# A change to a kernel

A Trainium2 kernel in Tile. Each change is traced through the code before it is run; then its result is given, and at the end why.

## The inputs

From the reference program:

~~~python
D_MODEL = 2048
BATCH = 1
SEQ = 256
DEPTH = 2
N_MIXERS = 3
D_FF = 4 * D_MODEL
NORM_EPS = 1e-6
ROPE_THETA = 500000.0
ROPE_FRACTION = 4
NEG_INF = -1e30
NSA_HEAD_DIM = 128
NSA_HEADS = D_MODEL // NSA_HEAD_DIM
NSA_KV_GROUPS = 4
NSA_CMP_BLOCK = 32
NSA_CMP_STRIDE = 16
NSA_SEL_BLOCK = 64
NSA_TOP_N = 16
NSA_WINDOW = 512
NSA_WIN_BLOCK = 128
NSA_QUERY_CHUNK = 64
NSA_FORCE_BONUS = 1e4
NSA_IN = (NSA_HEADS + 6 * NSA_KV_GROUPS) * NSA_HEAD_DIM + 3 * NSA_HEADS
GLA_HEADS = 4
GLA_KEY_DIM = D_MODEL // 2 // GLA_HEADS
GLA_VAL_DIM = D_MODEL // GLA_HEADS
GLA_GATE_RANK = 16
GLA_TAU = 16.0
GLA_CHUNK = 64
GLA_IN = GLA_HEADS * (2 * GLA_KEY_DIM + 2 * GLA_VAL_DIM) + GLA_GATE_RANK
SWA_HEAD_DIM = 64
SWA_HEADS = D_MODEL // SWA_HEAD_DIM
SWA_KV_HEADS = 4
SWA_WINDOW = 128
SWA_BLOCK = 128
SWA_IN = (SWA_HEADS + 2 * SWA_KV_HEADS) * SWA_HEAD_DIM
N_A = (DEPTH + N_MIXERS - 1) // N_MIXERS
N_B = (DEPTH + N_MIXERS - 2) // N_MIXERS
N_C = DEPTH // N_MIXERS
def setup_inputs(seed: int = 0) -> dict:
    key = jax.random.key(seed)
    keys = iter(jax.random.split(key, 32))
    def normal(shape, scale):
        return scale * jax.random.normal(next(keys), shape, jnp.float32)
    def gain(shape):
        return jnp.ones(shape, jnp.float32) + normal(shape, 0.05)
    nd = NSA_HEAD_DIM
    return {
        "x": normal((BATCH, SEQ, D_MODEL), 1.0),
        "norm_mix": gain((DEPTH, D_MODEL)),
        "norm_mlp": gain((DEPTH, D_MODEL)),
        "mlp_w_up": normal((DEPTH, D_MODEL, D_FF), D_MODEL ** -0.5),
        "mlp_w_down": normal((DEPTH, D_FF, D_MODEL), D_FF ** -0.5),
        "nsa_w_in": normal((N_A, D_MODEL, NSA_IN), D_MODEL ** -0.5),
        "nsa_w_out": normal((N_A, NSA_HEADS * nd, D_MODEL), (NSA_HEADS * nd) ** -0.5),
        "nsa_q_norm": gain((N_A, nd)),
        "nsa_k_norm": gain((N_A, 3, nd)),
        "nsa_cmp_pe": normal((N_A, 2, NSA_CMP_BLOCK, nd), 0.1),
        "nsa_cmp_w1": normal((N_A, 2, NSA_CMP_BLOCK * nd, nd), (NSA_CMP_BLOCK * nd) ** -0.5),
        "nsa_cmp_w2": normal((N_A, 2, nd, nd), nd ** -0.5),
        "gla_w_in": normal((N_B, D_MODEL, GLA_IN), D_MODEL ** -0.5),
        "gla_w_gate_up": normal((N_B, GLA_GATE_RANK, GLA_HEADS * GLA_KEY_DIM), GLA_GATE_RANK ** -0.5),
        "gla_b_gate": normal((N_B, GLA_HEADS * GLA_KEY_DIM), 0.01),
        "gla_o_norm": gain((N_B, GLA_VAL_DIM)),
        "gla_w_out": normal((N_B, GLA_HEADS * GLA_VAL_DIM, D_MODEL), (GLA_HEADS * GLA_VAL_DIM) ** -0.5),
        "swa_w_in": normal((N_C, D_MODEL, SWA_IN), D_MODEL ** -0.5),
        "swa_w_out": normal((N_C, SWA_HEADS * SWA_HEAD_DIM, D_MODEL), (SWA_HEADS * SWA_HEAD_DIM) ** -0.5),
        "swa_q_norm": gain((N_C, SWA_HEAD_DIM)),
        "swa_k_norm": gain((N_C, SWA_HEAD_DIM)),
        "swa_sinks": normal((N_C, SWA_HEADS), 0.5),
    }
def setup_inputs(seed=0):
    import zlib
    import numpy as np
    out = dict(_drawn_inputs(seed))
    spreads = {}
    factors = {'nsa_q_norm': 5.045, 'nsa_k_norm': 5.561, 'gla_b_gate': 8.0, 'gla_o_norm': 3.089}
    for name, (base, spread) in spreads.items():
        noise = np.random.default_rng([zlib.crc32(name.encode()), seed]).standard_normal(out[name].shape)
        drawn = base * np.exp(spread * noise) if base else spread * noise
        out[name] = __import__('jax').numpy.asarray(drawn.astype(out[name].dtype))
    for name, factor in factors.items():
        out[name] = (out[name] * factor).astype(out[name].dtype)
    return out
~~~

## The kernel

This version passes the check below. Parts that the changes do not touch are left out, as marked.

~~~python
import math
from contextlib import ExitStack
import numpy as np
import concourse.bass as bass
import concourse.tile as tile
from concourse import mybir
from concourse._compat import with_exitstack
F32 = mybir.dt.float32
F32R = mybir.dt.float32r
U8 = mybir.dt.uint8
AF = mybir.ActivationFunctionType
ALU = mybir.AluOpType
AX = mybir.AxisListType
P = 128
T = 256
NT = 2
D = 2048
KT = 16
NB = 4
DFF = 8192
EPS = 1e-6
NEG = -1e30
SCALE = P ** -0.5
GELU_C = math.sqrt(2.0 / math.pi)
class Plan:
    MARGIN = 250.0
    def __init__(self):
        self.t = {"pe": 0.0, "act": 0.0, "dve": 0.0, "pool": 0.0}
        self.done = {}
        self.slots = {}
        self.held = {}
        self.streams = []
    def key(self, ap):
        return ap.tensor.name
    def ready(self, *aps):
        return max([self.done.get(self.key(x), 0.0) for x in aps], default=0.0) + self.MARGIN
    def run(self, eng, cost, outs, ins):
        t = max([self.t[eng], self.t["pe"]] + [self.done.get(self.key(x), 0.0) + 60.0 for x in ins
                                               if x is not None and not isinstance(x, (int, float))])
        if eng == "pe":
            t = max([self.t["pe"]] + [self.done.get(self.key(x), 0.0) + 60.0 for x in ins])
        self.t[eng] = t + cost
        for o in outs:
            self.done[self.key(o)] = self.t[eng]
        return self.t[eng]
    def pool(self, tag, n):
        self.slots[tag] = [0.0] * n
    def can(self, needs):
        return all(sum(f <= self.t["pe"] for f in self.slots[tag]) >= n for tag, n in needs.items())
    def take(self, tag, ap):
        s = self.slots[tag]
        i = min(range(len(s)), key=lambda j: s[j])
        assert s[i] < 1e12, tag
        s[i] = 1e13
        self.held[self.key(ap)] = (tag, i)
    def give(self, ap, t=None):
        tag, i = self.held.pop(self.key(ap))
        self.slots[tag][i] = (self.t["pe"] if t is None else t) + 100.0
    def spawn(self, gen):
        s = {"gen": gen, "ready": 0.0, "need": {}, "done": False}
        self.streams.append(s)
        self._step(s)
        return s
    def _step(self, s):
        try:
            r = next(s["gen"])
            s["ready"], s["need"] = r if isinstance(r, tuple) else (r, {})
        except StopIteration:
            s["done"] = True
            self.streams.remove(s)
    def tick(self, slack=2500.0):
        taken = set()
        for s in list(self.streams):
            if max(self.t["act"], self.t["dve"]) > self.t["pe"] + slack:
                return
            if s["ready"] <= self.t["pe"]:
                if not (taken & set(s["need"])) and self.can(s["need"]):
                    self._step(s)
                else:
                    taken |= {tag for tag, n in s["need"].items() if not self.can({tag: n})}
    def drain(self, s):
        while not s["done"]:
            before = [(id(q), q["ready"], q["need"]) for q in self.streams]
            self.tick(1e9)
            if before == [(id(q), q["ready"], q["need"]) for q in self.streams]:
                self.t["pe"] += 50.0
                self.stuck = getattr(self, "stuck", 0) + 1
                assert self.stuck < 40000, [(q["gen"].__name__, q["gen"].gi_frame.f_lineno, q["ready"] - self.t["pe"], q["need"]) for q in self.streams] + [(k, v) for k, v in self.slots.items()]
    def wait(self, needs):
        while not all(sum(f < 1e12 for f in self.slots[tag]) >= n for tag, n in needs.items()):
            self.tick(1e9)
            self.t["pe"] += 50.0
            self.stuck = getattr(self, "stuck", 0) + 1
            assert self.stuck < 40000, (needs, [(q["gen"].__name__, q["gen"].gi_frame.f_lineno, q["ready"] - self.t["pe"], q["need"]) for q in self.streams] + [(k, v) for k, v in self.slots.items()])
@with_exitstack
def trunk_kernel(ctx: ExitStack, tc: tile.TileContext, a: dict, out: bass.AP):
    nc = tc.nc
    PS = bass.MemoryType.PSUM
    ctx.enter_context(tc.manual_schedule())
    W = Plan()
    uid = [0]
    def nm(s):
        uid[0] += 1
        return f"{s}_{uid[0]}"
    const = ctx.enter_context(tc.tile_pool(name="const", bufs=1))
    xpool = ctx.enter_context(tc.tile_pool(name="xpool", bufs=1))
    opool = ctx.enter_context(tc.tile_pool(name="opool", bufs=7))
    wraw = ctx.enter_context(tc.tile_pool(name="wraw", bufs=3))
    wsp = ctx.enter_context(tc.tile_pool(name="wsp", bufs=3))
    small = ctx.enter_context(tc.tile_pool(name="small", bufs=2))
    zpool = ctx.enter_context(tc.tile_pool(name="zpool", bufs=1))
    pacc = ctx.enter_context(tc.tile_pool(name="pacc", bufs=4, space=PS))
    paux = ctx.enter_context(tc.tile_pool(name="paux", bufs=4, space=PS))
    W.pool("aux", 4)
    W.pool("acc", 4)
    W.pool("op", 7)
    def free(ap):
        n = 1
        for d in ap.shape[1:]:
            n *= d
        return n
    def in_psum(ap):
        return W.key(ap).startswith("ps")
    def mm(dst, lhsT, rhs, **kw):
        n = free(rhs)
        if lhsT.dtype == F32R:
            c = n / 2.4 + 3 if n >= 128 else 107.0
        else:
            c = max(4 * n / 2.4 + 3, 214.0)
        W.run("pe", c, [dst], [lhsT, rhs])
        nc.tensor.matmul(dst, lhsT, rhs, skip_group_check=True, **kw)
    def transpose(dst, src, idn):
        W.run("pe", 56.0 if src.dtype == F32R else 110.0, [dst], [src])
        nc.tensor.transpose(dst, src, idn)
    def act(dst, src, func, bias=None, scale=None, acc=None):
        c = free(src) * 0.833 + (60 if in_psum(src) else 100)
        kw = {}
        outs = [dst]
        ins = [src]
        for k, v in (("bias", bias), ("scale", scale)):
            if v is not None:
                kw[k] = v
                if not isinstance(v, float):
                    c += 95
                    ins.append(v)
        if acc is not None:
            kw["accum_out"] = acc
            outs.append(acc)
            c += 95
        W.run("act", c, outs, ins)
        nc.scalar.activation(dst, src, func, **kw)
    def copy(dst, src):
        W.run("act", free(src) * 0.833 + (60 if in_psum(src) else 100), [dst], [src])
        nc.scalar.copy(dst, src)
    def tt(dst, x, y, op):
        W.run("dve", free(dst) * 1.042 + 75, [dst], [x, y])
        nc.vector.tensor_tensor(dst, x, y, op=op)
    def stt(dst, x, s, y, op0, op1):
        W.run("dve", free(dst) * 1.042 + 75, [dst], [x, s, y])
        nc.vector.scalar_tensor_tensor(dst, x, s, y, op0=op0, op1=op1)
    def ts(dst, x, s1, s2, op0, op1=None):
        W.run("dve", free(dst) * (1.042 if in_psum(x) else 0.53) + 100, [dst], [x, s1, s2])
        if op1 is None:
            nc.vector.tensor_scalar(dst, x, s1, None, op0=op0)
        else:
            nc.vector.tensor_scalar(dst, x, s1, s2, op0=op0, op1=op1)
    def vcopy(dst, src):
        W.run("dve", free(dst) * (1.042 if in_psum(src) else 0.53) + 75, [dst], [src])
        nc.vector.tensor_copy(dst, src)
    def reduce(dst, src, op, negate=False):
        W.run("dve", free(src) * 1.042 + 75, [dst], [src])
        nc.vector.tensor_reduce(dst, src, axis=AX.X, op=op, negate=negate)
    def recip(dst, src):
        W.run("dve", free(dst) * 8.3 + 75, [dst], [src])
        nc.vector.reciprocal(dst, src)
    def rpow(dst, src):
        W.run("pool", 2000.0, [dst], [src])
        nc.gpsimd.tensor_tensor(dst, src, mhalf[:src.shape[0], :free(src)], op=ALU.pow)
    def evac_split(hi, lo, src, scale):
        act(hi, src, AF.Copy, scale=scale)
        stt(lo, src, scale, hi.bitcast(F32), ALU.mult, ALU.subtract)
    def aux(shape, dtype=F32):
        t = paux.tile(shape, dtype, tag="aux", name=nm("psx"))
        W.take("aux", t)
        return t
    def acc():
        W.wait({"acc": 2})
        r = []
        for _ in range(NT):
            t = pacc.tile([P, 512], F32, tag="acc", name=nm("psa"))
            W.take("acc", t)
            r.append(t)
        return r
    def give(*aps):
        for x in aps:
            W.give(x, max(W.t["act"], W.t["dve"], W.t["pe"]))
    def slotted(pool, tag, n):
        W.pool(tag, n)
        def alloc(shape, dtype=F32):
            t = pool.tile(list(shape), dtype, tag=tag, name=nm(tag), bufs=n)
            W.take(tag, t)
            return t
        return alloc
    def operand():
        W.wait({"op": 1})
        t = opool.tile([P, 4, 2, T], F32R, tag="op", name=nm("op"))
        W.take("op", t)
        return t
    cid = const.tile([P, P + 4 * KT], F32, name="cid")
    nc.sync.dma_start(cid, a["cid"])
    ident = cid[:, 0:P]
    gains = cid[:, P:].rearrange("p (w k) -> p w k", k=KT)
    mhalf = const.tile([P, 8], F32, name="mhalf")
    nc.gpsimd.memset(mhalf, -0.5)
    xs = [xpool.tile([P, NT, 512], F32, name=f"xs{n}") for n in range(NB)]
    class Weights:
        AHEAD = 2
        def __init__(self, units):
            self.units = units
            self.raws = {}
            self.parts = {}
            self.loaded = 0
            self.cut = 0
            self.used = 0
        def load(self):
# ... lines 226 to 229 left out
            raw = wraw.tile([P, 2048], F32, tag="raw", name=nm("raw"))
            if m is None and i < 2:
                for h in range(2):
                    nc.sync.dma_start(raw[:, h * 1024:(h + 1) * 1024], ap[:, h * 1024:(h + 1) * 1024])
            elif m is None:
                nc.sync.dma_start(raw, ap)
            else:
                nc.sync.dma_start(raw[:, :KT * m], ap)
            self.raws[i] = raw
            self.loaded += 1
        def split(self):
            i = self.cut
            u, half = i // 2, i % 2
            if u >= len(self.units):
                return
            raw = self.raws[u]
            m = self.units[u][1]
            if m is None:
                src = raw[:, half * 1024:(half + 1) * 1024]
                hi = wsp.tile([P, 1024], F32R, tag="wh", name=nm("wh"))
                lo = wsp.tile([P, 1024], F32R, tag="wl", name=nm("wl"))
# ... lines 251 to 253 left out
            else:
                rv = raw[:, :KT * m].rearrange("p (k m) -> p k m", m=m)[:, 8 * half:8 * half + 8, :]
                w = wsp.tile([P, 8, 2, m], F32R, tag="wh", name=nm("wh"))
                copy(w[:, :, 0, :], rv)
# ... lines 258 to 260 left out
            if half == 1:
                del self.raws[u]
                self.load()
        def next(self):
            while self.cut <= self.used + self.AHEAD and self.cut < 2 * len(self.units):
                self.split()
            r = self.parts.pop(self.used)
            self.used += 1
            return r
    units = []
    for b in range(10):
        units += [(a["nsa_in"][b, kg], None) for kg in range(4)]
        if b == 3:
            units.append((a["nsa_gate"], 48))
    for half in range(2):
        units += [(a["nsa_out"][n, 2 * half + j], None) for n in range(NB) for j in range(2)]
    def mlp_units(layer):
        u = [(a["mlp_up"][layer, f], None) for f in range(8)]
        for c in range(8):
            if c < 7:
                u += [(a["mlp_up"][layer, 8 * (c + 1) + f], None) for f in range(8)]
            u += [(a["mlp_down"][layer, c, n, j], None) for n in range(NB) for j in range(2)]
        return u
    units += mlp_units(0)
    units.append((a["gla_lr"], 16))
    units += [(a["gla_in"][b, kg], None) for b in range(12) for kg in range(4)]
    units += [(a["gla_out"][n, kg], None) for n in range(NB) for kg in range(4)]
    units += mlp_units(1)
    weights = Weights(units)
    def mode_a(op, ps, kts, before=None):
        k0, k1 = kts[0], kts[-1]
        for i in range(0, len(kts), 2):
# ... lines 293 to 297 left out
            for t in range(NT):
                for j, kt in enumerate(pair):
# ... lines 300 to 303 left out
                    xl = o[:, kt % 4, 1, t * P:(t + 1) * P]
                    mm(ps[t], xh, wh, start=(kt == k0), stop=False)
                    mm(ps[t], xh, wl, start=False, stop=False)
                    mm(ps[t], xl, wh, start=False, stop=(kt == k1))
                    W.tick()
    def gate_product(m, op, before=None):
        W.wait({"aux": 1})
        ps = aux([P, 512])
        for hf in range(2):
            w = weights.next()
            for k in range(8):
                kt = 8 * hf + k
                if before is not None:
                    before(kt)
                mm(ps[:2 * m, :], w[:, k, :, :].rearrange("p a m -> p (a m)"),
                   op[kt // 4][:, kt % 4, :, :].rearrange("p a b -> p (a b)"), start=(kt == 0), stop=(kt == KT - 1))
        ga = zpool.tile([P, T], F32, tag="junk", name=nm("ga"))
        copy(ga[:2 * m, :], ps[:2 * m, 0:T])
        gz = zpool.tile([P, T], F32, tag="gz", name=nm("gz"))
# ... lines 323 to 326 left out
    def transposed(src, cols):
        pt = aux([P, 2, NT, P])
        for j, c in enumerate(cols):
            for t in range(NT):
                transpose(pt[:, j, t, :], src[:, t, c:c + P], ident)
        return pt
    class Prep:
        def __init__(self, which):
            self.which = which
            self.op = [None] * NB
            self.st = [None] * NB
            self.ss = small.tile([P, NT, NB], F32, tag="ss", name=nm("ss"))
        def start(self, n):
            self.st[n] = W.spawn(self.block(n))
        def block(self, n):
# ... lines 342 to 344 left out
            for jj in range(2):
                yield 0.0, {"aux": 1}
                pt = transposed(xs[n], [(2 * jj + j) * P for j in range(2)])
                for j in range(2):
                    k = 2 * jj + j
                    g = gains[:, self.which, 4 * n + k:4 * n + k + 1]
                    evac_split(o[:, k, 0, :], o[:, k, 1, :], pt[:, j, :, :].rearrange("p t k -> p (t k)"), g)
                give(pt)
            self.sq[n] = W.spawn(self.squares(n))
        sq = {}
        def squares(self, n):
            for t in range(NT):
                yield 0.0
                junk = zpool.tile([P, 512], F32, tag="junk", name=nm("junk"))
                act(junk, xs[n][:, t, :], AF.Square, acc=self.ss[:, t, n:n + 1])
        def before(self, kt):
            if kt % 4 == 0 and not self.st[kt // 4]["done"]:
                W.drain(self.st[kt // 4])
        def free(self):
            for o in self.op:
                W.give(o)
        def mean(self):
            for n in range(NB):
                W.drain(self.sq[n])
            ms = small.tile([P, NT], F32, tag="ms", name=nm("ms"))
            reduce(ms, self.ss, ALU.add)
            ts(ms, ms, 1.0 / D, EPS, ALU.mult, ALU.add)
            return ms
        def rstd(self):
            r = small.tile([P, NT], F32, tag="rstd", name=nm("rstd"))
            rpow(r, self.mean())
            return r
    def mlp(prep, after, last):
        op = prep.op
        with tc.tile_pool(name="mlpz", bufs=2) as zp:
            def do_up(c):
                hts = []
                for f in range(8):
                    if f % 4 == 0:
                        if c % 2:
                            ht = operand()
                        else:
                            ht = zp.tile([P, 4, 2, T], F32R, tag="ht", name=nm("ht"))
                        hts.append(ht)
                    W.wait({"aux": 1})
                    ps = aux([P, 512])
                    for half in range(2):
                        hi, lo = weights.next()
                        for j in range(8):
# ... lines 394 to 396 left out
                            o = op[kt // 4]
                            mm(ps, hi[:, j * P:(j + 1) * P], o[:, kt % 4, :, :].rearrange("p a b -> p (a b)"),
                               start=(kt == 0), stop=False)
                            mm(ps[:, T:2 * T], lo[:, j * P:(j + 1) * P], o[:, kt % 4, 0, :], start=False,
                               stop=(kt == KT - 1))
                            if j % 2:
                                W.tick()
                    zt = zp.tile([P, T], F32, tag="zt", name=nm("zt"))
                    copy(zt, ps[:, 0:T])
                    zz = zp.tile([P, T], F32, tag="zz", name=nm("zz"))
                    tt(zz, ps[:, T:2 * T], zt, ALU.add)
                    give(ps)
                    zr = zp.tile([P, T], F32, tag="zr", name=nm("zr"))
# ... lines 410 to 413 left out
            def do_down(c, hts, r2):
                for n in range(NB):
                    ps = acc()
                    mode_a(hts, ps, list(range(8)))
                    for t in range(NT):
                        stt(xs[n][:, t, :], ps[t], r2[:, t:t + 1], xs[n][:, t, :], ALU.mult, ALU.add)
                        if last and c == 7:
                            nc.sync.dma_start(out[t * P:(t + 1) * P, n * 512:(n + 1) * 512], xs[n][:, t, :])
                    give(*ps)
                    if c == 7 and after is not None:
                        after.start(n)
                if c % 2:
                    for ht in hts:
                        W.give(ht)
            cur = do_up(0)
            r2 = small.tile([P, NT], F32, tag="r2", name=nm("r2"))
            recip(r2, prep.mean())
            for c in range(8):
                nxt = do_up(c + 1) if c < 7 else None
                if c == 6:
                    prep.free()
                do_down(c, cur, r2)
                cur = nxt
    def nsa(prep, after):
        op = prep.op
        G, HPG = 4, 4
        with tc.tile_pool(name="nsa1", bufs=1) as s1, tc.tile_pool(name="nsa2", bufs=1) as s2:
            t4 = slotted(s2, "t4", 2)
            qtile = slotted(s2, "qT", 4)
            ptile = slotted(s2, "p", 2)
            pttile = slotted(s2, "pT", 2)
            rtile = slotted(s2, "rope", 1)
            cst = {}
            def constants():
                identr = s1.tile([P, P], F32R, name="identr")
                vcopy(identr, ident)
                maskf = t4([P, 288])
                nc.gpsimd.dma_start(maskf, a["nsa_mask"])
                maskr = s1.tile([P, 288], F32R, name="maskr")
                cs = zpool.tile([P, NT, 2, 32], F32, tag="gz", name="cs")
                nc.gpsimd.dma_start(cs, a["rope_tok"])
                csc = s1.tile([64, 2, 32], F32, name="csc")
                nc.gpsimd.dma_start(csc, a["rope_cmp"])
                gb = s1.tile([P, 4, 32], F32, name="gb")
                nc.gpsimd.dma_start(gb, a["nsa_g"][:, 0:32].partition_broadcast(P))
                gcol = s1.tile([P, 4], F32, name="gcol")
                nc.gpsimd.dma_start(gcol, a["nsa_gT"])
                nc.gpsimd.memset(gcol[0:32, :], 1.0)
                w2 = s1.tile([P, 2, P], F32, name="w2")
                nc.gpsimd.dma_start(w2, a["cmp_w2"])
                pe = s1.tile([P, 2, 32], F32, name="pe")
                nc.gpsimd.dma_start(pe, a["cmp_pe"])
                stack = s1.tile([96, 48], F32, name="stack")
                nc.gpsimd.dma_start(stack, a["gate_stack"])
                vsel = s1.tile([48, 2], F32, name="vsel")
                nc.gpsimd.dma_start(vsel, a["cmp_sel"])
                cst.update(identr=identr, maskr=maskr, gcol=gcol, w2=w2, pe=pe, stack=stack, vsel=vsel,
                           maskf=maskf, cs=cs, csc=csc, gb=gb)
            def tables():
# ... lines 473 to 477 left out
                for w in (0, 2, 3):
                    tb = s1.tile([P, 2, NT, 32], F32, name=f"tab{w}")
                    def bc(lo, hi):
                        return gb[:, w, lo:hi].unsqueeze(1).to_broadcast([P, NT, hi - lo])
# ... lines 482 to 486 left out
                tabc = s1.tile([64, 2, 32], F32, name="tabc")
# ... lines 488 to 491 left out
            def factors():
                rstd = prep.rstd()
                r2d = s1.tile([P, NT], F32, name="r2d")
                tt(r2d, rstd, rstd, ALU.mult)
                ts(r2d, r2d, 1.0 / P, None, ALU.mult)
                rhalf = s1.tile([P, NT], F32, name="rhalf")
                ts(rhalf, rstd, 0.5, None, ALU.mult)
                cst.update(rstd=rstd, r2d=r2d, rhalf=rhalf)
            kT = [s1.tile([P, 2, 528], F32R, name=f"kT{g}") for g in range(G)]
            vv = [s1.tile([P, 2, NT, 512], F32R, name=f"vv{i}") for i in range(2)]
            vC = s1.tile([48, G, P], F32R, name="vC")
            gt = s1.tile([P, NT, 48], F32, name="gt")
            def proj(before=None):
                ps = acc()
                mode_a(op, ps, list(range(KT)), before)
                return ps
            def normed(dst, ps):
                rstd, r2d = cst["rstd"], cst["r2d"]
                f = small.tile([P, NT, HPG], F32, tag="f", name=nm("f"))
# ... lines 511 to 514 left out
                for t in range(NT):
                    for h in range(HPG):
                        sq = zpool.tile([P, P], F32, tag="sq", name=nm("sq"), bufs=2)
# ... lines 518 to 522 left out
                f2 = small.tile([P, NT * HPG], F32, tag="f2", name=nm("f2"))
                rpow(f2, f.rearrange("p t h -> p (t h)"))
                yield W.ready(f2)
                fo = small.tile([P, NT, HPG], F32, tag="fo", name=nm("fo"))
# ... lines 527 to 532 left out
            def rope(tile_, tb):
                v = tile_.rearrange("p t (h d) -> p t h d", d=P)
                nh = v.shape[2]
                rt = rtile([P, 2, NT, nh, 32])
                ra, rb = rt[:, 0], rt[:, 1]
                def bc(w, lo, hi):
                    return tb[:, w, :, lo:hi].unsqueeze(2).to_broadcast([P, NT, nh, hi - lo])
                tt(ra, v[:, :, :, 0:32], bc(0, 0, 32), ALU.mult)
                tt(rb[:, :, :, 0:16], v[:, :, :, 16:32], bc(1, 0, 16), ALU.mult)
                tt(rb[:, :, :, 16:32], v[:, :, :, 0:16], bc(1, 16, 32), ALU.mult)
                tt(v[:, :, :, 0:32], ra, rb, ALU.add)
                W.give(rt, W.t["dve"])
# ... lines 545 to 555 left out
                        kv = kT[g0 + j][:, :, 16:528].rearrange("p a (t b k) -> p a t b k", b=2, k=P)
                        evac_split(kv[:, 0, :, br, :], kv[:, 1, :, br, :], pt[:, j, :, :],
                                   cst["gcol"][:, 2 + br:3 + br])
                    give(pt)
                W.give(kn)
            def values(ps, v):
                for t in range(NT):
                    evac_split(v[:, 0, t, :], v[:, 1, t, :], ps[t], cst["rstd"][:, t:t + 1])
                    give(ps[t])
            def compress(ps, which):
                yield 0.0, {"t4": 2}
                kc = t4([P, NT, 512])
                kcT = t4([P, G, T])
                while "rstd" not in cst:
                    yield 0.0
                for t in range(NT):
                    act(kc[:, t, :], ps[t], AF.Copy, scale=cst["rstd"][:, t:t + 1])
                    W.give(ps[t], W.t["act"])
                for gg in range(2):
                    yield W.ready(kc), {"aux": 1}
                    pt = transposed(kc, [(2 * gg + j) * P for j in range(2)])
                    vcopy(kcT[:, 2 * gg:2 * gg + 2, :], pt.rearrange("p j t k -> p j (t k)"))
                    give(pt)
                W.give(kc)
                raws = []
                for u in range(2):
                    yield 0.0, {"pT": 1}
                    raw = pttile([P, 1024])
                    nc.sync.dma_start(raw, a["cmp_w1"][which, u])
                    W.done[W.key(raw)] = W.t["pe"] + 9000.0
                    raws.append(raw)
                yield 0.0, {"aux": 1}
                ph = aux([P, 512])
                for u in range(4):
                    yield W.ready(kcT), {"qT": 1}
                    blk = qtile([P, 8, G, 16])
                    nc.gpsimd.memset(blk[:, :, :, 15:16], 0.0)
                    W.run("pool", 300.0, [blk], [])
                    for g in range(G):
                        src = kcT[:, g, 8 * u:]
                        src = bass.AP(tensor=src.tensor, offset=src.offset,
                                      ap=[list(src.ap[0]), [1, 8], [16, 15]])
                        tt(blk[:, :, g, 0:15], src,
                           cst["pe"][:, which, 8 * u:8 * u + 8].unsqueeze(2).to_broadcast([P, 8, 15]), ALU.add)
                    if u == 3:
                        W.give(kcT, W.t["dve"])
                    yield W.ready(blk, raws[u])
                    for l in range(8):
                        mm(ph[:, 0:64], raws[u][:, l * P:(l + 1) * P],
                           blk[:, l, :, :].rearrange("p g c -> p (g c)"),
                           start=(u == 0 and l == 0), stop=(u == 3 and l == 7))
                        if l == 3:
                            yield 0.0
                    W.give(blk)
                    W.give(raws[u])
                    if u < 2:
                        yield 0.0, {"pT": 1}
                        raw = pttile([P, 1024])
                        nc.sync.dma_start(raw, a["cmp_w1"][which, u + 2])
                        W.done[W.key(raw)] = W.t["pe"] + 9000.0
                        raws.append(raw)
                sq = zpool.tile([P, 64], F32, tag="gl1", name=nm("gl"))
                act(sq, ph[:, 0:64], AF.Square)
                xh = zpool.tile([P, 64], F32, tag="gl2", name=nm("gl"))
                act(xh, ph[:, 0:64], AF.Copy, scale=0.5)
                W.give(ph, W.t["act"])
                yield W.ready(xh)
                ts(sq, sq, 2 * 0.044715, 2.0, ALU.mult, ALU.add)
                tt(sq, sq, xh, ALU.mult)
                yield W.ready(sq)
                th = zpool.tile([P, 64], F32, tag="gl3", name=nm("gl"))
                act(th, sq, AF.Tanh, scale=GELU_C)
                yield W.ready(th)
                ge = zpool.tile([P, 64], F32, tag="gl4", name=nm("gl"))
                stt(ge, th, 1.0, xh, ALU.add, ALU.mult)
                w2 = cst["w2"]
                if which == 0:
                    yield W.ready(ge), {"aux": 1}
                    pk = aux([P, 512])
                    mm(pk[:64, 0:P], ge, w2[:, 0, :], start=True, stop=True)
                    sqk = zpool.tile([64, P], F32, tag="sq", name=nm("sqk"), bufs=2)
                    ssk = small.tile([64, 1], F32, tag="ssk", name=nm("ssk"))
                    act(sqk, pk[:64, 0:P], AF.Square, acc=ssk)
                    kk = s1.tile([64, P], F32, name="kk")
                    copy(kk, pk[:64, 0:P])
# ... lines 641 to 643 left out
                    rk = small.tile([64, 1], F32, tag="rk", name=nm("rk"))
# ... lines 645 to 647 left out
                    ra = zpool.tile([64, 32], F32, tag="gl1", name=nm("rca"))
                    rb = zpool.tile([64, 32], F32, tag="gl2", name=nm("rcb"))
# ... lines 650 to 661 left out
                else:
                    ge3 = zpool.tile([P, G, 3, 16], F32, tag="sq", name="ge3", bufs=2)
# ... lines 664 to 666 left out
                    for g in range(G):
                        mm(pv[:48, g * P:(g + 1) * P], ge3[:, g, :, :].rearrange("p a c -> p (a c)"),
                           w2[:, 1, :], start=True, stop=True)
                    vh = ptile([48, 512], F32R)
                    copy(vh, pv[:48, :])
                    yield W.ready(vh)
                    vl = zpool.tile([48, 512], F32, tag="junk", name="vl")
# ... lines 674 to 678 left out
            def gate():
                gz = gate_product(48, op)
                def rest():
                    yield W.ready(gz), {"aux": 1}
                    pt = aux([P, 512])
                    for t in range(NT):
                        mm(pt[:, t * 48:(t + 1) * 48], gz[:96, t * P:(t + 1) * P], cst["stack"], start=True, stop=True)
                    for t in range(NT):
                        act(gt[:, t, :], pt[:, t * 48:(t + 1) * 48], AF.Tanh, scale=cst["rhalf"][:, t:t + 1])
                    W.give(pt, W.t["act"])
                    yield W.ready(gt)
                    ts(gt, gt, 0.5, 0.5, ALU.mult, ALU.add)
                return W.spawn(rest())
            def queries(ps, g, heads):
# ... lines 693 to 697 left out
                for w in first_wait:
                    while not w["done"]:
                        yield 0.0
                yield 0.0, {"op": 1}
                oT = operand()
                oTs[g] = oT
                for hh in range(2):
                    yield W.ready(qs), {"aux": 1, "qT": 2}
                    pt = transposed(qs, [(2 * hh + j) * P for j in range(2)])
                    for j in range(2):
                        qT = qtile([P, 2, T], F32R)
                        evac_split(qT[:, 0, :], qT[:, 1, :], pt[:, j, :, :].rearrange("p t k -> p (t k)"),
                                   cst["gcol"][:, 0:1])
                        heads.append(W.spawn(attend(g, 2 * hh + j, qT, oT)))
                    give(pt)
                W.give(qs)
            def attend(g, h, qT, oT):
                k = kT[g]
                maskr = cst["maskr"]
                yield W.ready(qT, k), {"aux": 1, "p": 1}
                s0 = aux([P, 512])
                p = ptile([P, 800])
                def score(ps, lo, n, t, mask):
                    qh = qT[:, 0, t * P:(t + 1) * P]
                    ql = qT[:, 1, t * P:(t + 1) * P]
                    kh = k[:, 0, lo:lo + n]
                    kl = k[:, 1, lo:lo + n]
                    dst = ps[:, 0:n]
                    mm(dst, qh, kh, start=True, stop=False)
                    mm(dst, qh, kl, start=False, stop=False)
                    mm(ps[:, 0:mask.shape[-1]], cst["identr"], mask, start=False, stop=False)
                    mm(dst, ql, kh, start=False, stop=True)
                score(s0, 0, 272, 0, maskr[:, 0:272])
                mx = small.tile([P, 2, 2], F32, tag="mx", name=nm("mx"))
                nb0 = small.tile([P, 3], F32, tag="nb0", name=nm("nb0"))
                nb1 = small.tile([P, 3], F32, tag="nb1", name=nm("nb1"))
                sums = small.tile([P, 8], F32, tag="sums", name=nm("sums"))
                def largest(dst, src):
                    reduce(dst, src, ALU.max, negate=True)
                def ex(c0, src, nb_, br, i):
                    n = src.shape[-1]
                    act(p[:, c0:c0 + n], src, AF.Exp, bias=nb_[:, br:br + 1], scale=SCALE, acc=sums[:, i:i + 1])
# ... lines 740 to 750 left out
                score(s1b, 272, 256, 1, maskr[:, 16:272])
                W.give(qT)
                largest(nb1[:, 0:1], s1a[:, 0:16])
                largest(mx[:, 0, :], s1a[:, 16:272].rearrange("p (b k) -> p b k", b=2))
                largest(mx[:, 1, :], s1b[:, 0:256].rearrange("p (b k) -> p b k", b=2))
                tt(nb1[:, 1:3], mx[:, 0, :], mx[:, 1, :], ALU.min)
                ts(nb1, nb1, SCALE, None, ALU.mult)
                yield W.ready(nb1)
                ex(16, s1a[:, 0:16], nb1, 0, 3)
                ex(288, s1a[:, 16:144], nb1, 1, 4)
                ex(416, s1a[:, 144:272], nb1, 2, 5)
                yield 0.0
                ex(544, s1b[:, 0:128], nb1, 1, 6)
                ex(672, s1b[:, 128:256], nb1, 2, 7)
                W.give(s1a, W.t["act"])
                W.give(s1b, W.t["act"])
                yield W.ready(p)
                tt(sums[:, 4:6], sums[:, 4:6], sums[:, 6:8], ALU.add)
                wg = small.tile([P, 6], F32, tag="wg", name=nm("wg"))
                recip(wg, sums[:, 0:6])
                col = g * HPG + h
                wv = wg.rearrange("p (t b) -> p t b", b=3)
                tt(wv, wv, gt[:, :, 3 * col:3 * col + 3], ALU.mult)
                pc = p[:, 0:32].rearrange("p (t c) -> p t c", t=2)
                tt(pc, pc, wv[:, :, 0:1].to_broadcast([P, 2, 16]), ALU.mult)
                pv0 = p[:, 32:288].rearrange("p (b k) -> p b k", b=2)
                tt(pv0, pv0, wg[:, 1:3].unsqueeze(2).to_broadcast([P, 2, P]), ALU.mult)
                p3 = small.tile([P, NT, 3, 16], F32R, tag="p3", name=nm("p3"), bufs=2)
                copy(p3[:, :, 0:2, :], pc.unsqueeze(2).to_broadcast([P, NT, 2, 16]))
                yield W.ready(p3)
                pv1 = p[:, 288:800].rearrange("p (c b k) -> p c b k", b=2, k=P)
                tt(pv1, pv1, wg[:, 4:6].unsqueeze(1).unsqueeze(3).to_broadcast([P, 2, 2, P]), ALU.mult)
                tt(p3[:, :, 2, :], pc, p3[:, :, 0, :].bitcast(F32), ALU.subtract)
                yield W.ready(p, p3), {"aux": 2, "pT": 1}
                pta = aux([P, 512])
                ptb = aux([P, 512])
                ptc = ptb[:, 256:512].bitcast(F32R)
                for b in range(2):
                    transpose(pta[:, b * 256:b * 256 + P], p[:, 32 + b * P:32 + (b + 1) * P], ident)
                    transpose(pta[:, b * 256 + P:(b + 1) * 256], p[:, 288 + b * P:288 + (b + 1) * P], ident)
                for b in range(2):
                    transpose(ptb[:, b * P:(b + 1) * P], p[:, 544 + b * P:544 + (b + 1) * P], ident)
                for t in range(NT):
                    transpose(ptc[:48, t * P:(t + 1) * P], p3[:, t, :, :].rearrange("p a c -> p (a c)"),
                              cst["identr"])
                W.give(p)
                pT = pttile([P, 2, 768], F32R)
                pTc = small.tile([48, T], F32R, tag="pTc", name=nm("pTc"), bufs=2)
                copy(pT[:, 0, 0:512], pta)
                copy(pT[:, 0, 512:768], ptb[:, 0:256])
                tt(pT[:, 1, 0:512], pta, pT[:, 0, 0:512].bitcast(F32), ALU.subtract)
                W.give(pta, W.t["dve"])
                yield 0.0
                vcopy(pTc, ptb[:48, 256:512])
                tt(pT[:, 1, 512:768], ptb[:, 0:256], pT[:, 0, 512:768].bitcast(F32), ALU.subtract)
                W.give(ptb, W.t["dve"])
                yield W.ready(pT, pTc), {"aux": 1}
                po = aux([P, 512])
                v = vv[g // 2]
                for i, (br, t, lo) in enumerate(((0, 0, 0), (0, 1, 512), (1, 1, 640), (1, 0, 256))):
                    gs = slice(br * 256 + (g % 2) * P, br * 256 + (g % 2 + 1) * P)
                    n = P if t else T
                    dst = po[:, T - n:T]
                    ph_, pl_ = pT[:, 0, lo:lo + n], pT[:, 1, lo:lo + n]
                    mm(dst, v[:, 0, t, gs], ph_, start=(i == 0), stop=False)
                    mm(dst, v[:, 0, t, gs], pl_, start=False, stop=False)
                    mm(dst, v[:, 1, t, gs], ph_, start=False, stop=False)
                mm(po[:, 0:T], vC[:, g, :], pTc, start=False, stop=True)
                W.give(pT)
                copy(oT[:, h, 0, :], po[:, 0:T])
                tt(oT[:, h, 1, :], po[:, 0:T], oT[:, h, 0, :].bitcast(F32), ALU.subtract)
# ... lines 822 to 833 left out
            for i in range(2):
# ... lines 835 to 837 left out
                if i == 0:
                    first_wait.append(gate())
                for j in range(2):
                    g = 2 * i + j
                    qst.append(W.spawn(queries(proj(), g, heads[g])))
            prep.free()
            def ready(kt):
                if not qst[kt // 4]["done"]:
                    W.drain(qst[kt // 4])
                if not heads[kt // 4][kt % 4]["done"]:
                    W.drain(heads[kt // 4][kt % 4])
            for half in range(2):
# ... lines 850 to 859 left out
    def wrap(fn):
        yield 0.0
        fn()
    def gla(prep, after):
        op = prep.op
        NLEV = 8
        with tc.tile_pool(name="gla1", bufs=1) as s1, tc.tile_pool(name="gla2", bufs=1) as s2:
            g4 = slotted(s2, "g4", 6)
            g8 = slotted(s2, "g8", 2)
            kqt = slotted(s2, "kq", 2)
            atile = slotted(s2, "ath", 2)
            cum = s1.tile([P, NLEV + 1, P], F32R, name="cum")
            cumf = g8([P, NLEV + 1, P])
            nc.gpsimd.dma_start(cumf, a["gla_cum"])
            lmask = s1.tile([P, 7, 64], U8, name="lmask")
            lmaskf = zpool.tile([P, 7, 64], F32, tag="junk", name="lmaskf")
            nc.gpsimd.dma_start(lmaskf, a["gla_mask"])
            onorm = s1.tile([P, 4], F32, name="onorm")
# ... lines 878 to 882 left out
            nc.gpsimd.dma_start(bias, a["gla_b"].partition_broadcast(P))
            W.done[W.key(cumf)] = W.done[W.key(bias)] = W.t["pe"] + 12000.0
            lah = s1.tile([P, NT, 1024], F32R, name="lah")
            lal = s1.tile([P, NT, 1024], F32R, name="lal")
            cst = {}
            def consts():
                yield W.ready(cumf)
                vcopy(cum, cumf)
                W.give(cumf, W.t["dve"])
            def masks():
                vcopy(lmask, lmaskf)
# ... lines 894 to 896 left out
            def factors():
                rstd = prep.rstd()
                rq = s1.tile([P, NT], F32, name="rq")
                ts(rq, rstd, 1.0 / 16.0, None, ALU.mult)
                rhalf = s1.tile([P, NT], F32, name="rhalf2")
                ts(rhalf, rstd, 0.5, None, ALU.mult)
                cst.update(rstd=rstd, rq=rq, rhalf=rhalf)
            def decays():
# ... lines 905 to 908 left out
                for t in range(NT):
# ... lines 910 to 912 left out
                    for hf in range(2):
                        yield 0.0, {"aux": 1}
                        ps = aux([P, 512])
                        mm(ps, lr[:32, t * P:(t + 1) * P], wgu[:, hf * 512:(hf + 1) * 512], start=True, stop=True)
                        stt(z[:, hf * 512:(hf + 1) * 512], ps, rstd[:, t:t + 1],
                            bias[:, hf * 512:(hf + 1) * 512], ALU.mult, ALU.add)
# ... lines 919 to 923 left out
                    ts(z, z, 0.0, None, ALU.min)
                    zmin.append(z)
                    zexp.append(e)
                W.give(wgu)
                W.give(bias, W.t["dve"])
# ... lines 929 to 943 left out
            def proj():
                ps = acc()
                mode_a(op, ps, list(range(KT)))
                return ps
            def copy_scaled(ps, col):
                W.wait({"g4": 1})
                dst = g4((P, NT, 512))
                for t in range(NT):
                    act(dst[:, t, :], ps[t], AF.Copy, scale=col[:, t:t + 1])
                    W.give(ps[t], W.t["act"])
                return dst
            def planes(src, kq, side):
                for h in range(2):
                    yield W.ready(src), {"aux": 1}
                    pt = transposed(src, [(2 * h + cc) * P for cc in range(2)])
                    copy(kq[h][:, :, side, :], pt.rearrange("p c t k -> p c (t k)"))
                    W.give(pt, W.t["act"])
            def diagonals(q, k, dg, wait):
                for h in range(2):
                    yield W.ready(q, k)
                    for t in range(NT):
                        junk = zpool.tile([P, 512], F32, tag="junk", name=nm("dj"))
# ... lines 966 to 969 left out
                for w in wait:
                    while not w["done"]:
                        yield 0.0
                W.give(q, max(W.t["dve"], W.t["pe"]))
                W.give(k, max(W.t["dve"], W.t["pe"]))
            def attn(hd, kq, dg, wait, res):
                while not all(w["done"] for w in wait):
                    yield 0.0
                e = []
                for cc in range(2):
# ... lines 980 to 982 left out
                    for t in range(NT):
                        for hf in range(2):
# ... lines 985 to 988 left out
                            dst = pe_.rearrange("p l k -> p (l k)")
                            mm(dst, lah[:, t, c:c + P], rhs, start=True, stop=False)
                            mm(dst, lal[:, t, c:c + P], rhs, start=False, stop=True)
                            tok = slice(t * P, (t + 1) * P)
                            if l0 + 4 <= NLEV:
# ... lines 994 to 998 left out
                    for l in range(NLEV):
# ... lines 1000 to 1006 left out
                        tt(ev, ev, src, ALU.mult)
                    e.append(et)
                W.give(kq, W.t["dve"])
                att = s1.tile([P, 3, P], F32, name=nm("att")) if not shared else shared[0]
                if not shared:
                    shared.append(att)
                yield W.ready(*e), {"aux": 1}
                pc = aux([P, 512])
                for cc in range(2):
                    mm(pc[:, 0:P], e[cc][:, 0, 0:P], e[cc][:, 0, P:T], start=(cc == 0), stop=(cc == 1))
                copy(att[:, 2, :], pc[:, 0:P])
                W.give(pc, W.t["act"])
                for t in range(NT):
# ... lines 1020 to 1022 left out
                    for l in range(1, NLEV):
                        hs = 128 >> l
                        for cc in range(2):
                            tok = e[cc][:, l, t * P:(t + 1) * P]
                            right = tok.rearrange("p (b s r) -> p b s r", s=2, r=hs)[:, :, 1, :]
                            dst = pa[:, l - 1, :].rearrange("p (b r) -> p b r", r=hs)
                            mm(dst, tok, right, start=(cc == 0), stop=(cc == 1))
                    if t == NT - 1:
                        for et in e:
# ... lines 1032 to 1046 left out
            def values(ps):
                W.wait({"g4": 2})
                vh, vl = g4((P, NT, 512), F32R), g4((P, NT, 512), F32R)
                for t in range(NT):
                    evac_split(vh[:, t, :], vl[:, t, :], ps[t], cst["rstd"][:, t:t + 1])
                    give(ps[t])
                return vh, vl
            def swish(ps):
                W.wait({"g4": 1})
                sr = g4((P, NT, 512))
                for t in range(NT):
                    act(sr[:, t, :], ps[t], AF.Tanh, scale=cst["rhalf"][:, t:t + 1])
                for t in range(NT):
                    stt(sr[:, t, :], sr[:, t, :], 1.0, ps[t], ALU.add, ALU.mult)
                    W.give(ps[t], W.t["dve"])
                return sr
            def head_out(hd, wait, att, v, sr):
                while not wait["done"]:
                    yield 0.0
                ah = att[0]
# ... lines 1067 to 1070 left out
                ss = small.tile([P, NT], F32, tag="oss", name=nm("oss"))
                pos = []
                for t in range(NT):
# ... lines 1074 to 1080 left out
                    junk = zpool.tile([P, 512], F32, tag="junk", name=nm("junk"))
# ... lines 1082 to 1088 left out
                ro = small.tile([P, NT], F32, tag="ro", name=nm("ro"))
# ... lines 1090 to 1107 left out
            for pr in range(2):
# ... lines 1109 to 1117 left out
                dg = small.tile([P, 2, NT], F32, tag="dg", name=nm("dg"))
# ... lines 1119 to 1128 left out
            def ready(kt):
                if kt % 4 == 0 and not ost[kt // 4]["done"]:
                    W.drain(ost[kt // 4])
# ... lines 1132 to 1145 left out
        W.done[W.key(xs[n])] = (3000.0, 6000.0, 10000.0, 14000.0)[n]
# ... lines 1147 to 1151 left out
def _units_a(w):
    k, n = w.shape
    return w.reshape(k // 512, 4, P, n // 512, 512).transpose(3, 0, 2, 1, 4).reshape(n // 512, k // 512, P, 2048)
def _cols_b(w):
    return w.reshape(KT, P, w.shape[1]).transpose(1, 0, 2).reshape(P, -1)
def _constants():
# ... lines 1158 to 1160 left out
    def table(pos):
        ang = (pos.astype(np.float32)[:, None] * inv[None, :]).astype(np.float32)
        co, si = np.cos(ang), np.sin(ang)
        return np.stack([np.concatenate([co, co], -1), np.concatenate([-si, si], -1)], 1).astype(np.float32)
    pos = np.arange(T)
    c["rope_tok"] = table(pos).reshape(NT, P, 2, 32).transpose(1, 0, 2, 3)
    ends = np.tile(16 * np.arange(16) + 31, 4)
# ... lines 1168 to 1171 left out
    def cmp_mask(qpos):
        ok = (16 * cc + 31 <= qpos) & (cc < 15)
        ok = ok | ((cc == 15) & (qpos < 31))
        return np.where(ok, 0.0, NEG)
# ... lines 1176 to 1244 left out
def kernel(**inputs):
# ... lines 1246 to 1250 left out
    for n, v in arrays.items():
        feeds[f"in_{n}_dram"] = v
        aps[n] = nc.dram_tensor(f"in_{n}_dram", v.shape, mybir.dt.from_np(v.dtype), kind="ExternalInput").ap()
    out = nc.dram_tensor("out_0_dram", (T, D), F32, kind="ExternalOutput").ap()
# ... lines 1255 to 1259 left out
~~~

## The check

Each version is built for the chip and then run in the instruction-level simulator with its race detector on. The run must end, and the outputs must be finite and agree with the reference within bounds. A version can fail by a data race, a semaphore race, a deadlock, NaN or inf, wrong values, a read of memory that it has not written, or a refusal by the build. The simulator fills memory that was never written with NaN and refuses most reads of bytes that still belong to an earlier tile. Tile gives a tile its slot at its first write; tiles of one tag take their slots in the order in which the code first writes them, while other ready work may be reordered; a deadlock over slots is found when the kernel is built. The race detector takes semaphore waits and drains, with what follows from them, as order. Queue order serves between TensorE's matmuls and transposes, except in the row-tile case below; on another engine it does not order a compute instruction's write after an earlier compute instruction's read, whatever the distance. It also counts as data races, when nothing orders them, two engines on one PSUM bank and 32-partition quadrant, reads included; two matmuls from different row tiles of one tiling mode into one bank and quadrant; and two Pool instructions in which different Q7 cores both read or both write the same 16 partitions, the cores being counted from each operand's start partition. A wait on an engine's compute instruction covers its earlier compute instructions. Most reads of SBUF or PSUM bytes last written under another tensor's name are refused, padding included.

## Change 1, to the kernel above

~~~diff
--- before.py
+++ after.py
@@ -439,9 +439,9 @@
         G, HPG = 4, 4
         with tc.tile_pool(name="nsa1", bufs=1) as s1, tc.tile_pool(name="nsa2", bufs=1) as s2:
             t4 = slotted(s2, "t4", 2)
-            qtile = slotted(s2, "qT", 4)
-            ptile = slotted(s2, "p", 2)
-            pttile = slotted(s2, "pT", 2)
+            qtile = slotted(s2, "qT", 5)
+            ptile = slotted(s2, "p", 3)
+            pttile = slotted(s2, "pT", 1)
             rtile = slotted(s2, "rope", 1)
             cst = {}
             def constants():
@@ -577,16 +577,13 @@
                     vcopy(kcT[:, 2 * gg:2 * gg + 2, :], pt.rearrange("p j t k -> p j (t k)"))
                     give(pt)
                 W.give(kc)
-                raws = []
-                for u in range(2):
+                yield 0.0, {"aux": 1}
+                ph = aux([P, 512])
+                for u in range(4):
                     yield 0.0, {"pT": 1}
                     raw = pttile([P, 1024])
                     nc.sync.dma_start(raw, a["cmp_w1"][which, u])
-                    W.done[W.key(raw)] = W.t["pe"] + 9000.0
-                    raws.append(raw)
-                yield 0.0, {"aux": 1}
-                ph = aux([P, 512])
-                for u in range(4):
+                    W.done[W.key(raw)] = W.t["pe"] + 7000.0
                     yield W.ready(kcT), {"qT": 1}
                     blk = qtile([P, 8, G, 16])
                     nc.gpsimd.memset(blk[:, :, :, 15:16], 0.0)
@@ -599,21 +596,15 @@
                            cst["pe"][:, which, 8 * u:8 * u + 8].unsqueeze(2).to_broadcast([P, 8, 15]), ALU.add)
                     if u == 3:
                         W.give(kcT, W.t["dve"])
-                    yield W.ready(blk, raws[u])
+                    yield W.ready(blk, raw)
                     for l in range(8):
-                        mm(ph[:, 0:64], raws[u][:, l * P:(l + 1) * P],
+                        mm(ph[:, 0:64], raw[:, l * P:(l + 1) * P],
                            blk[:, l, :, :].rearrange("p g c -> p (g c)"),
                            start=(u == 0 and l == 0), stop=(u == 3 and l == 7))
                         if l == 3:
                             yield 0.0
                     W.give(blk)
-                    W.give(raws[u])
-                    if u < 2:
-                        yield 0.0, {"pT": 1}
-                        raw = pttile([P, 1024])
-                        nc.sync.dma_start(raw, a["cmp_w1"][which, u + 2])
-                        W.done[W.key(raw)] = W.t["pe"] + 9000.0
-                        raws.append(raw)
+                    W.give(raw)
                 sq = zpool.tile([P, 64], F32, tag="gl1", name=nm("gl"))
                 act(sq, ph[:, 0:64], AF.Square)
                 xh = zpool.tile([P, 64], F32, tag="gl2", name=nm("gl"))
~~~

### Trace

1. The hunks, in order.
 - Hunk 1: tag "qT" goes from 4 to 5 slots, "p" from 2 to 3, "pT" from 2 to 1. These are the counts in `W.slots` and the `bufs` of the tiles.
 - Hunk 2, in `compress`: the two-deep prefetch into `raws` is removed, `ph` (one aux bank) is taken before the first `raw`, each trip of `u` allocates one `raw` on "pT" and loads `cmp_w1[which, u]`, and the modelled arrival drops from 9000 to 7000.
 - Hunk 3: the matmuls read `raw`, `W.give(raw)` replaces `W.give(raws[u])`, and the refill under `u < 2` disappears.

2. Space. A "qT" slot is 2*256*4 = 2048 B, and `blk` is 8*4*16*4 = 2048 B. A "p" slot is 800*4 = 3200 B. A "pT" slot is the larger of 2*768*4 = 6144 B and 1024*4 = 4096 B. The change is +2048 +3200 -6144 = -896 B per partition, so the pools shrink.

3. Does the new loop feed the right weights?
 - u=0: one "pT" slot is taken and `cmp_w1[which, 0]` is loaded. `blk` is built from `kcT[:, g, 0:]`, and eight matmuls read `raw[:, l*P:(l+1)*P]` with start at l=0.
 - u=2: chunk 2 is loaded, and `pe` columns 16..23 are used.
 - u=3: chunk 3 is loaded, and stop falls at l=7.
 The old order also paired chunk u with trip u. All 1024 columns are written by the DMA under the current tile's name before they are read. The values are unchanged.

4. Does the single "pT" slot give a race or a stale read? The DMA of trip u+1 rewrites the slot that the eight matmuls of trip u read. It is emitted after them, and Tile puts the release of the earlier tile on its readers. `W.done` only steers the order of emission. The 7000 ns figure is not a wait; the true wait comes from the DMA's tracked write. The Trainium skill's DMA page says that data has landed once the full increment has arrived, and that is the dependency Tile inserts. Closed.

5. Can `compress` block itself on "pT"? It asks `yield 0.0, {"pT": 1}` holding only `ph` and `kcT`. It then holds `raw` while it asks for one "qT". `W.give(raw)` closes each trip, so at most one raw is held per stream. The second `compress` needs `{"t4": 2}` of two slots, so it starts only after the first has given `kcT` at u == 3. By then the first needs no further `raw` slot. "qT" is otherwise taken by `queries` only after its loop over `first_wait`. Which streams are in that list is partly left out, but `attend` reads `vC` and the compressed part of `kT`. No cycle appears in the printed part.

6. How many heads can be in flight in `attend`? The entry is `yield W.ready(qT, k), {"aux": 1, "p": 1}` followed by `p = ptile([P, 800])`, and `W.give(p)` comes only after the transposes into `pta`, `ptb` and `ptc`. The "p" slots therefore bound the heads between these points, formerly at 2 and now at 3. `queries` spawns two heads per `hh`. With five "qT" slots the second pair can be spawned while the first two "qT" tiles are held, since 5 - 2 = 3 covers `"qT": 2`. Four slots allowed that as well, so "p" was the limit.

7. Which tiles live inside that window without a planner tag? They are `mx`, `nb0`, `nb1`, `sums`, `wg` and `p3`. All come from `small`, created with `bufs=2`; `p3` repeats `bufs=2`. Nothing calls `W.take` for them. With two heads, two slots always sufficed. With three heads there are three `sums` tiles for two slots.

8. Follow `sums`. Its first write is the accumulator output of the first `ex` on ACT. That stage of the first token tile is left out (740 to 750), but `sums[:, 0:6]` is read later and the printed `ex` calls fill only columns 3 to 7, so columns 0 to 2 are filled there. Its last read is `recip(wg, sums[:, 0:6])` on DVE, after `yield W.ready(nb1)`, a `yield 0.0` and `yield W.ready(p)`. The lifetime spans several yields.

9. Trips by hand. Heads A and B enter, each with one `s0` bank and one "p" slot. Head C finds the third "p" slot and a third aux bank of four, and enters too. A, B and C queue reductions over 272 columns on DVE, roughly 0.5 µs per head in the plan's costs. A then issues its first exponentials, writing sums_A. A's second-tile reductions cover 528 columns and sit behind those of B and C on DVE, so A waits for `nb1`. Meanwhile B writes sums_B and C reaches its first `ex`, which is the first write of sums_C.

10. What does that write need? Both slots of tag "sums" are held by A and B. C's `ex` on ACT must wait for the release of sums_A, whose last reader is `recip` of A on DVE. That `recip` needs `ex(672, ...)` of A, which is on ACT and emitted after C's `ex`. `tc.manual_schedule()` keeps the emitted order, and the Trainium skill's PSUM page gives ScalarE's queue as strict FIFO. ACT would wait on DVE, which waits on a later ACT instruction. That is a cycle over slots.

11. Could the aux banks keep C back? If A and B each hold `s1a` and `s1b`, all four banks are taken and C cannot enter until A gives its pair. C's exponentials might then come after A's `recip`. This protects only the order where C arrives late. When C enters while A and B hold just `s0`, nothing stops it: one bank and one "p" slot are free, and `can` asks for no more. With 16 heads spawned in groups of four, early arrival is likely at least once.

12. A second suspicion on aux: might three heads each hold `s0` and ask for two more banks? That depends on whether `s0` is given before the request, in the lines left out. It stays open and carries no weight. It would also end in the planner's `self.stuck < 40000` assertion.

13. The other side of "pT" = 1: a head holding `pT` asks for one aux bank to take `po`. Heads waiting for `"aux": 2, "pT": 1` hold only "p" and small tiles, so a bank can come free. This closes apart from step 12.

14. Weighing. `compress` is sound in values, order and space. The fault is the third head in flight over two-slot tags in `small`, met while the build places slots. It depends on the planner's interleaving, which cannot be fully followed, but the printed costs favour it. If it did not occur, the outputs would be correct. The forecast is a deadlock over slots found at build time.

Verdict before the run: it deadlocks (chance of passing: 27 in 100).

### Result

The version deadlocked.

~~~text
DeadlockException: Deadlock detected!
Tile raw_273_1525 (needed by I-1526, InstDMACopy from kernel.py::235) is waiting for a slot of tag 'raw' of pool 'wraw' (bufs=3); all of that tag's slots are held by raw_228_1323, raw_234_1361, raw_242_1406.
Tile sums_266_1477 (needed by I-1497, InstActivation from kernel.py::151) is waiting for a slot of tag 'sums' of pool 'small' (bufs=2); all of that tag's slots are held by sums_254_1448, sums_260_1461.
Tile psx_275_1531 (needed by I-1536, InstMatmult from kernel.py::131) is waiting for a slot of tag 'aux' of pool 'paux' (bufs=4); all of that tag's slots are held by psx_261_1468, psx_269_1506, psx_270_1507, psx_274_1530.
If the tiles on a line above must be live at the same time, raise bufs= for their tag or give some of them another tag.
  line 1246, in kernel: with tile.TileContext(nc) as tc:
~~~

## Trying a fix

Step 10 found it: ScalarE's I-1497, the first write of sums_266_1477, waits while sums_254_1448 and sums_260_1461 fill the two slots. The raw and psx lines are waits beside it. Three "p" heads need three slots for sums, and nb0, nb1, wg and p3 are given three alike; `mx` lives within one step.

~~~diff
--- before.py
+++ after.py
@@ -721,7 +721,7 @@
                 score(s0, 0, 272, 0, maskr[:, 0:272])
                 mx = small.tile([P, 2, 2], F32, tag="mx", name=nm("mx"))
-                nb0 = small.tile([P, 3], F32, tag="nb0", name=nm("nb0"))
-                nb1 = small.tile([P, 3], F32, tag="nb1", name=nm("nb1"))
-                sums = small.tile([P, 8], F32, tag="sums", name=nm("sums"))
+                nb0 = s2.tile([P, 3], F32, tag="nb0", name=nm("nb0"), bufs=3)
+                nb1 = s2.tile([P, 3], F32, tag="nb1", name=nm("nb1"), bufs=3)
+                sums = s2.tile([P, 8], F32, tag="sums", name=nm("sums"), bufs=3)
                 def largest(dst, src):
                     reduce(dst, src, ALU.max, negate=True)
@@ -758,5 +758,5 @@
                 yield W.ready(p)
                 tt(sums[:, 4:6], sums[:, 4:6], sums[:, 6:8], ALU.add)
-                wg = small.tile([P, 6], F32, tag="wg", name=nm("wg"))
+                wg = s2.tile([P, 6], F32, tag="wg", name=nm("wg"), bufs=3)
                 recip(wg, sums[:, 0:6])
                 col = g * HPG + h
@@ -767,5 +767,5 @@
                 pv0 = p[:, 32:288].rearrange("p (b k) -> p b k", b=2)
                 tt(pv0, pv0, wg[:, 1:3].unsqueeze(2).to_broadcast([P, 2, P]), ALU.mult)
-                p3 = small.tile([P, NT, 3, 16], F32R, tag="p3", name=nm("p3"), bufs=2)
+                p3 = s2.tile([P, NT, 3, 16], F32R, tag="p3", name=nm("p3"), bufs=3)
                 copy(p3[:, :, 0:2, :], pc.unsqueeze(2).to_broadcast([P, NT, 2, 16]))
                 yield W.ready(p3)
~~~

These tiles are last read before `W.give(p)`, so three slots match three heads. The planner never counts them, so the emitted order stays. Placing them in `s2` keeps the cost inside `nsa`: one more slot each adds 4 * 32 + 384 = 512 B, against 896 B saved, and `small` shrinks for the later phases. The remaining risk is another uncounted tag, perhaps in a left-out line, that this deadlock hid. Chance of passing: 84 in 100.

The patched version passed the check.

The run confirms that three slots each for `nb0`, `nb1`, `sums`, `wg` and `p3` end the deadlock; it was not run on a chip. It does not show which of the other four tags needed the third slot beside `sums`, the only one of the five that the message names, nor test the move to `s2` alone. It cures the fault and gives up no part of the change. That `mx` "lives within one step", and `nb0`'s last read, rest partly on left-out lines 740 to 750.

## Why change 1 failed

The rule that decides comes from the message: tiles of one tag live at once may not outnumber its slots. `Plan` counts only what `W.take` is told of, so the small tiles of a head are limited only through the slots of the tiles it does count. Before the change `slotted(s2, "p", 2)` protected them: two heads between `ptile([P, 800])` and `W.give(p)` matched two slots per tag.

On a chip. The build stops while the instructions are being ordered, so no program exists and nothing reaches a chip.

The trace in hindsight. The forecast was right. Steps 7 to 10 decided it. One count is off: step 11 says "one bank and one "p" slot are free", but with only two `s0` held, 4 - 2 = 2 banks are free; the conclusion stands.

Step 9's timing rested on left-out lines and planner estimates, so how far the earlier heads had got is likely at best. Step 7 lists `mx` with the tiles at risk, yet the patched version passes with `mx` at two slots; its printed writes and reads have no yield between them.

The result settles step 11's doubt about early arrival. Step 12's doubt did not stop the planner, since Tile reported the failure and not the `self.stuck` assertion; the patched version shows no such stall. Steps 5 and 13 agree with a message that names neither "pT" nor "qT".

To carry over. When a change raises the slot count that limits how many coroutines are in flight, list every tile whose life lies inside that window and compare its tag's `bufs` with the new limit, explicit overrides such as `p3`'s included.
